# A change to a kernel

A Trainium2 kernel in raw Bass. Each change is traced through the code before it is run; then its result is given, and at the end why.

## The inputs

From the reference program:

~~~python
D_MODEL = 1024
BATCH = 1
SEQ = 256
DEPTH = 2
DN_HEADS = 8
DN_DK = 128
DN_DV = 128
DN_CONV = 4
DN_CHUNK = 64
SB_HEADS = 8
SB_DH = 64
SB_BLOCK = 128
D_FF = 3584
N_EXPERTS = 8
TOP_K = 2
MOE_BLOCK = 128
EPS = 1e-6
N_DENSE = (DEPTH + 1) // 2
N_MOE = DEPTH // 2
N_BRANCH = 2
DN_QK = DN_HEADS * DN_DK
DN_V = DN_HEADS * DN_DV
SB_W = SB_HEADS * SB_DH
_WIDTHS = (2 * DN_QK + DN_V, DN_V, DN_HEADS, DN_HEADS, SB_W, SB_W, SB_W, N_BRANCH * D_MODEL)
IN_COLS = sum(_WIDTHS)
SPLIT_AT = tuple(int(s) for s in np.cumsum(_WIDTHS)[:-1])
N_A_LAYERS = DEPTH // 2
N_B_LAYERS = DEPTH - N_A_LAYERS
D_FF_2 = 2816
RMS_EPS = 1e-6
S5_GROUP_CH = 16
S5_GROUPS = D_MODEL // S5_GROUP_CH
S5_STATE = 64
DT_MIN = 0.001
DT_MAX = 0.1
N_HEADS = 16
HEAD_DIM = D_MODEL // N_HEADS
N_KV_HEADS = 4
Q_PER_KV = N_HEADS // N_KV_HEADS
CMP_LEN = 32
CMP_STRIDE = 16
CMP_HIDDEN = 2 * HEAD_DIM
SEL_LEN = 64
SEL_TOPN = 8
WIN = 512
WIN_QB = 128
SEL_QB = 64
N_BRANCH_2 = 3
ATTN_SCALE = HEAD_DIM ** -0.5
def setup_inputs(seed=0):
    out = dict(first_inputs(seed))
    for name, value in second_inputs(seed + 1).items():
        if name != "x":
            out[name + "_2"] = value
    return out
def setup_inputs(seed=0):
    import zlib
    import numpy as np
    out = dict(_drawn_inputs(seed))
    spreads = {}
    factors = {'dn_out_norm': 4.417,
     'router_b': 4.964,
     'ffn1_norm_2': 4.886,
     'mix_norm_2': 6.028,
     'ffn2_norm_2': 5.365,
     's5_a_re_2': 64.0,
     's5_a_im_2': 2.705,
     's5_log_dt_2': 2.775,
     's5_b_re_2': 3.764,
     's5_b_im_2': 3.806,
     's5_c_re_2': 3.769,
     's5_c_im_2': 3.762,
     'kv_norm_2': 8.0,
     'k_norm_cmp_2': 36.566,
     'k_norm_slc_2': 8.0,
     'k_norm_win_2': 8.0,
     'cmp_pos_k_2': 8.0,
     'q_norm_2': 8.0,
     'cmp_pos_v_2': 8.0}
    for name, (base, spread) in spreads.items():
        noise = np.random.default_rng([zlib.crc32(name.encode()), seed]).standard_normal(out[name].shape)
        drawn = base * np.exp(spread * noise) if base else spread * noise
        out[name] = __import__('jax').numpy.asarray(drawn.astype(out[name].dtype))
    for name, factor in factors.items():
        out[name] = (out[name] * factor).astype(out[name].dtype)
    return out
~~~

## The kernel

This version passes the check below. Parts that the changes do not touch are left out, as marked.

~~~python
from contextlib import ExitStack
import concourse.bass as bass
from concourse import mybir
import numpy as np
F32 = mybir.dt.float32
U32 = mybir.dt.uint32
F32R = mybir.dt.float32r
ALU = mybir.AluOpType
ACT = mybir.ActivationFunctionType
AX = mybir.AxisListType.X
P = 128
TOK = 256
NT = TOK // P
D = 1024
KT = D // P
# ... lines 16 to 23 left out
PAIRS = 32
# ... lines 25 to 32 left out
    at, out = 0, {}
# ... lines 34 to 59 left out
UPDATED = (1, 2, 3, 4, 6, 7, 8, 10, 11)
FINAL_NORM = 4
def program(nc, A):
    ctx = ExitStack()
    with ctx:
        def sb(name, cols, dt=F32):
            return ctx.enter_context(nc.sbuf_tensor(name, [P, cols], dt))
        sems = {}
        def sem(name):
            if name not in sems:
                sems[name] = ctx.enter_context(nc.semaphore(name))
            return sems[name]
# ... lines 72 to 76 left out
        def event(name):
            for group, names in ATTENTION.items():
                if name in names:
                    return sem(group), names.index(name) + 1
        def mixer(name, l):
            for group, names in MIXER.items():
                if name in names:
                    return sem(group), l * len(names) + names.index(name) + 1
        def at(name, count, stage=0, total=None):
            return sem(name), stage * (TOTAL[name] if total is None else total) + count
# ... lines 87 to 92 left out
        WORK = 28160
        HB, FSB, FGB = WORK, WORK + 2048, WORK + 3072
        with nc.sbuf_tensor("before_gathered", [P, 8192], F32), nc.sbuf_tensor("gathered", [P, 8192], F32) as GATHERED:
            pass
        with nc.sbuf_tensor("big", [P, WORK], F32) as BIG, nc.sbuf_tensor("tail", [P, 4096], F32) as TAIL:
# ... lines 98 to 100 left out
        H = TAIL[:, 0:KT * TOK]
# ... lines 102 to 110 left out
        SM = sb("small", 1280)
        SMU = sb("small_idx", 32, U32)
        PS = ctx.enter_context(nc.psum_tensor("banks", [P, 8 * 512], F32))
        bank = [PS[:, b * 512:(b + 1) * 512] for b in range(8)]
        def view(t, off, dims, p0=0, pn=P):
            if t is BIG and off >= WORK:
                t, off = TAIL, off - WORK
            a = t if isinstance(t, bass.AP) else t[:, :]
            row = a.ap[0][0]
            return bass.AP(tensor=a.tensor, offset=a.offset + p0 * row + off, ap=[[row, pn]] + dims)
# ... lines 121 to 124 left out
        ident = con("ident")
# ... lines 126 to 131 left out
        SQ0 = HB
        EG, WT, ST = FSB, FGB, HB
        LTS, UBUF = HB, SLOT["D"]
        OD, OSB = SLOT["E"], SLOT["F"]
        ZB, VT = CONV + 2048, HB + 1024
        SP = (FSB, CONV + 5120, SBQ, SBQ + 768)
        GR, YE, YT, SELT, XW, XH, XL = 0, 2048, 4096, 6144, 16384, 22528, 23552
# ... lines 139 to 150 stand in the diff
        QB, OB, LG, PT, CPT = 0, 2048, 4096, 10240, HB
        ROW = 512
        GROUPS = 8
        SRCD, POSM, HID_A = (SRC, FSB), 384, KT2
        KCW, ROWS = 4 * NCMP, 4 * 16 - 1
# ... lines 156 to 162 left out
        def big(off, width, p0=0, pn=P):
            if off >= WORK:
                return TAIL[p0:p0 + pn, off - WORK:off - WORK + width]
            return BIG[p0:p0 + pn, off:off + width]
# ... lines 167 to 170 left out
        def half(b, t):
            return bank[b][:, t * TOK:(t + 1) * TOK]
# ... lines 173 to 241 left out
        def _(sp):
# ... lines 243 to 292 left out
            first = -(-rest // RING)
# ... lines 294 to 310 left out
        def _(pe):
# ... lines 312 to 315 left out
            def cols_unit(n, dst, kt=KT, tiles=2, src=H, rounds=0, width=TOK, src_off=0, normed=None, quarter=None):
                arrived(n, rounds)
                for t in range(tiles):
                    for k in range(kt):
                        if normed is not None and t == 0:
                            pe.wait_ge(*at("normed", k + 1, normed))
# ... lines 322 to 325 left out
                                       start=(k == 0), stop=(k == kt - 1))
                mm.then_inc(sem("unit_done"), 1)
            def norm(i, b, SQ0=SQ0):
                for t in range(KT):
                    if t % 2 == 0:
# ... lines 331 to 336 stand in the diff
                        norm(0, 7)
                    pe.wait_ge(sem("weighted"), (n + 1) * KT)
                    for t in range(2):
                        for chain in range(2):
                            mm = pe.matmul(bank[n // 2][:, 2 * (n % 2) + t:2 * (n % 2) + t + 1],
# ... lines 342 to 351 left out
            def beta_gates(l, k):
                pe.wait_ge(*at("normed", k + 1, 2 * l))
                for n in range(NT):
                    mm = pe.matmul(bank[6][:, n * 16:n * 16 + 16], H[:, k * TOK + n * P:k * TOK + (n + 1) * P],
                                   par("w_ba", 16, l * 128 + k * 16), start=(k == 0 and n == 0), stop=(k == KT - 1),
                                   skip_group_check=True)
                if k % 2:
                    mm.then_inc(sem("ba"), 1)
            def ada_later(first, count, o, col):
                pe.wait_ge(sem("ada_weighed"), (first + count) * WEIGH_OPS)
# ... lines 362 to 381 left out
            def cols_split(n, dst, room, first=None, low=HB):
                for t in range(2):
                    for k in range(KT):
                        if first is not None and t == 0 and k % 2 == 0:
                            pe.wait_ge(*at("h_low", k // 2 + 1, INPUTS[first]))
# ... lines 387 to 414 left out
            def delta(l):
# ... lines 416 to 424 left out
                for which in (1, 0):
                    for b in range(4):
# ... lines 427 to 433 left out
                        mm.then_inc(sem("kk"), 1)
# ... lines 435 to 474 left out
                def z(h):
                    p0 = 64 * (h % 2)
# ... lines 477 to 484 left out
                    pe.matmul(o[:, TOK:TOK + P], BIG[p0:p0 + 64, SBK + j + P:SBK + j + 2 * P],
                              BIG[p0:p0 + 64, SBQ + j + P:SBQ + j + 2 * P], start=True, stop=True).then_inc(sem("z_ps"), 1)
# ... lines 487 to 562 left out
            def stick(l):
                for h in range(HEADS):
                    if h % 2 == 0:
                        pe.wait_ge(*at("stick_p", h // 2 + 1, l, 4))
                    p0 = 64 * (h % 2)
# ... lines 568 to 735 left out
            def ffn_split(name, blocks, base, room):
                n, sp0, b0 = UN[name], SPLITS[name], SPLIT_BLOCKS[name]
                def step(p, i=0):
# ... lines 739 to 745 left out
                    if which < 2:
# ... lines 747 to 751 left out
                        else:
                            cols_split(n + p, lambda t: half(2 * (b % 2) + which, t), room, name if p == 0 else None)
                    else:
                        pe.wait_ge(sem("g_low"), i * 2 + (b0 + b + 1))
                        def out(o, f):
                            c = (f * KT + o) * P
                            g = (b % 2) * 512 + f * TOK
                            return product(half(4 + o // 2, o % 2), parts(w_high(room, n + p) + c, P),
                                           ring_low[r][:, c:c + P], parts(FSB + g, TOK), parts(FGB + g, TOK),
                                           p == 4 and f == 0 and o % 2 == 0, True, skip_group_check=True)
                        if p == 3 * blocks - 1:
                            if name == "ffn":
# ... lines 764 to 771 stand in the diff
                                mm = out(o, 1)
                                if o % 2 and o < KT - 1:
                                    mm.then_inc(sem("bank_out"), 1)
                        else:
                            for f in range(2):
# ... lines 777 to 798 left out
            for l in range(LAYERS):
# ... lines 800 to 812 left out
                for k in range(KT):
                    pe.wait_ge(*at("normed", k + 1, 3))
                    for n in range(NT):
                        mm = pe.matmul(bank[0][:, n * 8:n * 8 + 8], H[:, k * TOK + n * P:k * TOK + (n + 1) * P],
                                       par("router_w", 8, k * 8), start=(k == 0 and n == 0), stop=(k == KT - 1),
                                       skip_group_check=True)
# ... lines 819 to 836 left out
            for t in range(KT):
                if t % 2 == 0:
                    pe.wait_ge(*at("norm_sq", t // 2 + 1, SUMMED.index(FINAL_NORM)))
# ... lines 840 to 852 left out
            pe.wait_ge(sem("bt"), 1)
            def glu_row(k):
                pe.wait_ge(sem("y_gelu"), k + 1)
                for u in range(2):
                    n = UN["glu"] + u
                    if k == 0:
                        arrived(n)
                    for t in range(2):
                        mm = pe.matmul(half(6 + u, t), tile(n, k * 2 + t), big(YB + k * TOK, TOK), start=(k == 0 and t == 0),
                                       stop=(k == KT - 1), skip_group_check=True)
                    if k == KT - 1:
                        mm.then_inc(sem("unit_done"), 1)
            def bias_tables():
                pe.wait_ge(sem("bu_read"), KT)
                pe.matmul(bank[2][0:QH, 0:256], par("rel_bias", 16, pn=32), con("onehot", 256, 255, pn=32), start=True, stop=True)
                for n in range(NT):
                    for c in range(NCMP):
                        x = 255 + n * P - 16 * c - 31
# ... lines 871 to 902 stand in the diff
            for u in range(2, 4):
                cols_unit(UN["glu"] + u, lambda t: half(u - 2, t), src=BIG, src_off=YB)
            ffn2("ffn2_0")
            norm(8, 0)
            def turn_values(t0, o):
                for n in range(NT):
                    for m in range(2):
                        mm = pe.transpose(o[:, (n * 2 + m) * P:(n * 2 + m + 1) * P], big(KV + (t0 + m) * TOK + n * P, P), ident)
                return mm
            def kv_unit(u):
                cols_unit(UN["kv"] + u, lambda t: half(u, t), normed=None if u else 8)
# ... lines 914 to 960 left out
            def qhead(h, n):
                p0 = 64 * (h % 2)
                return BIG[p0:p0 + 64, QB + (h // 2) * TOK + n * P:QB + (h // 2) * TOK + (n + 1) * P]
            def logits(i):
                g, br = i // 2, i % 2
                pe.wait_ge(sem("q_normed"), g + 1)
                for hh in range(4):
                    h = 4 * g + hh
                    p0 = 64 * (h % 2)
                    if i:
                        pe.wait_ge(sem("logits_out"), 4 * (i - 1) + hh + 1)
                    kk = KD + br * 1024 + g * TOK
# ... lines 973 to 990 left out
            def weigh_values(i, r, hh):
                g, br = i // 2, i % 2
                h = 4 * g + hh
                p0 = 64 * (h % 2)
# ... lines 995 to 997 left out
                pe.matmul(o, big(VN + br * 512 + g * 64, 64), big(pt_at(i, hh), TOK), start=(br == 0 and hh < 2), stop=False,
                          skip_group_check=True)
                mm = pe.matmul(o1, big(VN + br * 512 + 256 + g * 64, 64), big(pt_at(i, hh) + TOK, P), start=False, stop=False,
                               skip_group_check=True)
# ... lines 1002 to 1012 left out
            for n in range(NT):
                for h in range(QH):
                    g = h // 4
                    p0 = 64 * (h % 2)
# ... lines 1017 to 1040 left out
        def _(ve):
            def lk(ins):
                link(ve, "vector_step", ins)
            def tt(out, a, b, op):
                return ve.tensor_tensor(out, a, b, op)
            def norm_v(i, scale_off, shift, dst=None, split=None, room=ROOM):
                dst = H if dst is None else dst
                def h_low(c):
# ... lines 1049 to 1051 left out
                    tt(parts(HB + c * 512, 512), H[:, c * 512:(c + 1) * 512], parts(h_high(room) + c * 512, 512).bitcast(F32),
                       ALU.subtract).then_inc(sem("h_low"), 1)
                if split is not None:
                    w_low(UN[split], SPLITS[split] + 1, room)
                if i in SUMMED:
                    ve.wait_ge(*at("norm_rs", 1, SUMMED.index(i)))
                for t in range(KT):
                    w = NSC[:, t:t + 1] if scale_off is None else par(scale_off[0], 1, scale_off[1] + t)
                    ve.scalar_tensor_tensor(dst[:, t * TOK:(t + 1) * TOK], X[:, t * TOK:(t + 1) * TOK], w, RS[:, :],
                                            ALU.mult, ALU.mult).then_inc(sem("norm_scaled" if shift else "normed"), 1)
# ... lines 1062 to 1066 left out
            def raw_low(name, room, c):
                ve.wait_ge(*at("h_high", c + 1, INPUTS[name]))
                for t in (2 * c, 2 * c + 1):
# ... lines 1070 to 1072 left out
                    if t % 2 == 0:
                        ins.then_inc(sem("normed"), 2)
# ... lines 1075 to 1080 left out
            def ffn_split_v(name, blocks, base, room, beside=None):
                n, sp0, b0 = UN[name], SPLITS[name], SPLIT_BLOCKS[name]
                rows = view(RS, 0, [[0, 2], [1, TOK]])
                def step(p, i=0):
# ... lines 1085 to 1087 left out
                    if p == 0 and name in UNSCALED:
                        w_low(n + 2, sp0 + 3, room)
                        ve.wait_ge(*at("norm_rs", 1, SUMMED.index(7 if name == "ffn2_0" else 11)))
# ... lines 1091 to 1124 left out
            def slots_low(i, q):
                ve.wait_ge(sem("x_high"), i * 84 + (q + 1))
                r = (MOE + q) % RING
                tt(ring_low[r][:, :], ring[r][:, :], parts(slot_at(q), UNIT).bitcast(F32), ALU.subtract).then_inc(sem("x_low"), 1)
# ... lines 1129 to 1199 left out
                    ins.then_inc(sem("x_new"), 1)
# ... lines 1201 to 1243 left out
                        ins.then_inc(sem("x_new"), 1)
# ... lines 1245 to 1359 left out
            for l in range(LAYERS):
# ... lines 1361 to 1435 left out
                for b in range(4):
                    x = b * 512
                    ve.wait_ge(*at("gr", b + 1, l, 4))
                    tt(chains(SLOT["B"] + x, 4), view(bank[b], 0, [[P, 4], [1, P]]), view(SM, 80 + 4 * b, [[1, 4], [0, P]]),
                       ALU.subtract).then_inc(sem("gr_read"), 1)
# ... lines 1441 to 1443 left out
                tt(SM[:, 112:128], SM[:, 96:112], SM[:, 80:96], ALU.subtract).then_inc(mixer("kd_arg", l)[0], 1)
                for b in range(4):
                    ve.wait_ge(*at("kk", b + 1, l, 8))
# ... lines 1447 to 1457 left out
                for s in range(6):
                    for q in range(4):
                        ve.wait_ge(*at("level_p", 4 * s + q + 1, l, 24))
                        inverse = big(SLOT["E" if s < 5 else "F"] + q * 512, 512)
                        tt(inverse, inverse, bank[6 + q % 2][:, :], ALU.subtract).then_inc(sem("level_t"), 1)
# ... lines 1463 to 1529 left out
                def sum_low(name, source):
                    for b in range(4):
                        ve.wait_ge(*at("h_high", b + 1, INPUTS[name]))
                        tt(parts(SUM_LOW + b * 512, 512), big(source + b * 512, 512),
                           parts(h_high(ROOM_UP) + b * 512, 512).bitcast(F32), ALU.subtract).then_inc(sem("h_low"), 1)
# ... lines 1535 to 1537 left out
                for c in range(4):
                    ve.wait_ge(*at("h_high", c // 2 * 2 + 2, INPUTS[f"osb{l}"]))
                    tt(parts(OSB + c * TOK, TOK), half(2 + c // 2, c % 2), parts(OSB_HIGH + c * TOK, TOK).bitcast(F32), ALU.subtract)                        .then_inc(sem("h_low"), 1)
# ... lines 1541 to 1555 left out
                for t in range(KT):
# ... lines 1557 to 1561 left out
                    if t % 2:
                        ins.then_inc(sem("x_new"), 1)
# ... lines 1564 to 1566 left out
                if l == 0:
                    ffn_split_v("ffn", BLK1, 0, ROOM, weigh_beside)
                    mod_later(2, bank[1][:, 0:24], 40, 24)
                    for t in range(KT):
# ... lines 1571 to 1573 left out
                        if t % 2:
                            ins.then_inc(sem("x_new"), 1)
# ... lines 1576 to 1581 left out
                tt(view(SM, 48, [[1, 2]]), view(SM, 17, [[8, 2]]), view(SM, 16, [[8, 2]]), ALU.subtract).then_inc(sem("route_arg"), 1)
# ... lines 1583 to 1628 left out
            def ffn2(name, l, last=False):
# ... lines 1630 to 1636 left out
                elif name in UNSCALED:
# ... lines 1638 to 1642 left out
                done_blocks += BLK2
                for b in range(4):
                    x_ready(b, name, BLK2, 1 + ("ffn1_0", "ffn2_0", "ffn1_1", "ffn2_1").index(name))
                    ve.scalar_tensor_tensor(X[:, b * 512:(b + 1) * 512], bank[4 + b][:, :], 0.5, X[:, b * 512:(b + 1) * 512],
                                            ALU.mult, ALU.add).then_inc(sem("result" if last else "x_new"), 1)
# ... lines 1648 to 1656 stand in the diff
                    lk(tt(table(TS, n), table(TS, 0), cw, ALU.mult))
                if 1 in phases:
                    lk(tt(t1, table(TS, 0), sw, ALU.mult))
                    lk(tt(table(TC, n), table(TC, n), t1, ALU.subtract))
                if 2 in phases:
                    lk(tt(t1, table(TC, 0), sw, ALU.mult))
# ... lines 1663 to 1680 stand in the diff
                    if p == 8:
                        ve.wait_ge(sem("final_rs"), 1)
                    t = p - 8
                    ve.scalar_tensor_tensor(X[:, t * TOK:(t + 1) * TOK], X[:, t * TOK:(t + 1) * TOK], par("final_norm", 1, t), LNB[:, :],
                                            ALU.mult, ALU.mult).then_inc(sem("normed"), 1)
                if p > 3:
                    s5_tables(p)
                    return
# ... lines 1689 to 1694 stand in the diff
                def bc(off):
                    return view(SM, off, [[1, 32], [0, 16]], p0, 64)
                def dst(off):
                    return view(BIG, off + 16 * g, [[32, 32], [1, 16]], p0, 64)
                tmp = [view(BIG, S5TMP + i * 512, [[16, 32], [1, 16]], p0, 64) for i in range(2)]
                zro, zio = 768 + 96, 768 + 128
                if p % 2 == 0:
                    tt(dst(BBX), src(0), bc(zro), ALU.mult)
                    tt(tmp[0], src(1), bc(zio), ALU.mult)
                    tt(dst(BBX + 1024), src(1), bc(zro), ALU.mult)
                    lk(tt(tmp[1], src(0), bc(zio), ALU.mult))
                    tt(dst(BBX), dst(BBX), tmp[0], ALU.subtract)
                    lk(tt(dst(BBX + 1024), dst(BBX + 1024), tmp[1], ALU.add))
                else:
# ... lines 1709 to 1754 stand in the diff
            lk(ve.tensor_copy(BIG[0:QH, BTAB + 127:BTAB + 383], bank[2][0:QH, 0:256]))
            ve.nop().then_inc(event("bias_tab")[0], 1)
            for n in range(NT):
                tt(view(BIG, CB + n * QH * NCMP, [[NCMP, QH], [1, NCMP]]), view(bank[3], n * QH * NCMP, [[1, QH], [QH, NCMP]]),
                   view(CON, CC["cmp_add"] + n * NCMP, [[0, QH], [1, NCMP]]), ALU.add)
            w_low(UN["ffn2_0"], SPLITS["ffn2_0"] + 1, ROOM2["ffn2_0"])
            for b in range(4):
                ve.wait_ge(sem("glu_sig"), b + 1)
                lk(tt(big(SLOT["D"] + b * 512, 512), big(SLOT["D"] + b * 512, 512), big(YB + b * 512, 512), ALU.mult))
                tt(X[:, b * 512:(b + 1) * 512], X[:, b * 512:(b + 1) * 512], big(SLOT["D"] + b * 512, 512), ALU.add)\
                    .then_inc(sem("x_new"), 1)
# ... lines 1766 to 1898 left out
            ve.nop().then_inc(event("cmp_arg")[0], 1)
            for i in range(GROUPS):
                if i + 2 < GROUPS:
                    logits_out(i + 2)
                if i == 0:
# ... lines 1904 to 1912 left out
                    ve.nop().then_inc(event("cmp_p")[0], 1)
# ... lines 1914 to 1919 left out
            for b in range(4):
                ve.wait_ge(sem("unit_done"), UN["w_o"] + b + 1)
                tt(X[:, b * 512:(b + 1) * 512], X[:, b * 512:(b + 1) * 512], bank[b][:, :], ALU.add).then_inc(sem("x_new"), 1)
# ... lines 1923 to 1929 left out
        def _(se):
            act = se.activation
            def lk(ins):
                link(se, "scalar_step", ins)
            def w_hi(n, room, i=0, done=1):
                se.wait_ge(sem(f"loaded{n % RING}"), i * 16 + 16 * (n // RING + 1))
                se.wait_ge(sem("unit_done"), i * RING + (n - done))
                act(parts(w_high(room, n), UNIT), ring[n % RING][:, :], ACT.Copy).then_inc(sem("w_high"), 1)
            def ffn_split_s(name, blocks, base, room):
                n, b0 = UN[name], SPLIT_BLOCKS[name]
                def step(p, i=0):
# ... lines 1941 to 1952 left out
                    if which == 1:
                        se.wait_ge(sem("gated"), i * 2 + (base + b + 1))
                        act(parts(FSB + g, 512), FG[:, g:g + 512], ACT.Copy).then_inc(sem("g_high"), 1)
# ... lines 1956 to 1964 left out
            def norm_raw(i, name, room):
                if name != "ffn2_0":
                    w_hi(UN[name], room)
                for c in range(4):
                    se.wait_ge(*at("x_new", c + 1, UPDATED.index(i)))
# ... lines 1970 to 1977 left out
                se.wait_ge(*at("norm_sum", 1, SUMMED.index(i)))
# ... lines 1979 to 2007 left out
                            bias=MOD[:, l * 48 + part * 8 + t:l * 48 + part * 8 + t + 1]).then_inc(sem("normed"), 1)
# ... lines 2009 to 2036 left out
            def slots_expert_s(i, e):
                units = 3 * BLK1 * EXPERTS
                for b in range(BLK1):
# ... lines 2040 to 2046 left out
                    act(turned(FSB, b), bank[6 + b % 2][:, 0:TOK], ACT.Copy).then_inc(sem("x_turned_high"), 1)
# ... lines 2048 to 2100 left out
            se.nop().then_inc(sem("evac"), 6)
            norms = 0
            for l in range(LAYERS):
# ... lines 2104 to 2106 left out
                def evacuate(p, dst):
# ... lines 2108 to 2111 left out
                    act(dst, bank[u % RING][:, :], ACT.Copy).then_inc(sem("evac"), 1)
# ... lines 2113 to 2129 left out
                for p in range(12, PROJECTIONS):
# ... lines 2131 to 2133 left out
                    if l and p == 13:
# ... lines 2135 to 2138 left out
                        se.nop().then_inc(sem("s5_trig"), 1)
# ... lines 2140 to 2160 left out
                se.nop().then_inc(mixer("decay_exp", l)[0], 1)
                for b in range(4):
                    se.wait_ge(*at("kk", 5 + b, l, 8))
                    act(big(SLOT["A"] + b * 512, 512), bank[b][:, :], ACT.Copy).then_inc(sem("qk_out"), 1)
                for b in range(4):
                    se.wait_ge(*at("lt", b + 1, l, 4))
                    act(big(SLOT["C"] + b * 512, 512), bank[4 + b][:, :], ACT.Copy).then_inc(sem("lt_out"), 1)
                for s in range(6):
                    for q in range(4):
                        se.wait_ge(*at("level_u", 4 * s + q + 1, l, 24))
                        act(big(UBUF + q * 512, 512), bank[q][:, :], ACT.Copy).then_inc(sem("level_uc"), 1)
                        se.wait_ge(*at("level_turned", 4 * s + q + 1, l, 24))
                        act(big(SLOT["F"] + q * 512, 512), bank[4 + q % 2][:, :], ACT.Copy).then_inc(sem("level_f"), 1)
# ... lines 2174 to 2192 left out
                act(big(WT + 512, 512), bank[3][:, :], ACT.Copy, scale=-1.0).then_inc(mixer("w_neg", l)[0], 1)
# ... lines 2194 to 2210 left out
                def sum_high(b, source):
                    act(parts(h_high(ROOM_UP) + b * 512, 512), big(source + b * 512, 512), ACT.Copy).then_inc(sem("h_high"), 1)
# ... lines 2213 to 2219 left out
                for c in range(4):
                    act(parts(OSB_HIGH + c * TOK, TOK), half(2 + c // 2, c % 2), ACT.Copy).then_inc(sem("h_high"), 1)
# ... lines 2222 to 2234 left out
                for b in range(4):
# ... lines 2236 to 2239 left out
                    act(parts(HN_HIGH + b * 512, 512), bank[4 + b][:, :], ACT.Copy).then_inc(sem("hn_high"), 1)
# ... lines 2241 to 2256 left out
                done_blocks += BLK2
            ffn2("ffn1_0")
            norms += 1
            norm_s(norms)
            norms += 1
# ... lines 2262 to 2275 stand in the diff
            se.preload_act_table_set("sigmoid_and_others")
            for u in range(4):
                if u == 3:
                    w_hi(UN["ffn2_0"], ROOM2["ffn2_0"])
                se.wait_ge(sem("unit_done"), UN["glu"] + u + 1)
# ... lines 2281 to 2299 left out
            act(big(HID_A, 256, 0, ROWS), bank[6][0:ROWS, 0:256], ACT.Gelu_apprx_tanh).then_inc(event("hid")[0], 1)
# ... lines 2301 to 2308 left out
            def exps(i):
# ... lines 2310 to 2317 left out
                se.nop().then_inc(sem("row_exp"), 1)
# ... lines 2319 to 2345 left out
        def _(po):
            def lk(ins):
                link(po, "pool_step", ins)
# ... lines 2349 to 2351 left out
            po.memset(EPSB[:, 1:2], float(-0.5 * np.log(P))).then_inc(sem("eps_set"), 1)
            def ada_load(n):
                s, w, _ = ada_slot(n)
                po.dma_start(w, A["wall"][FIRST + n]).then_inc(sem(f"ada_loaded{s}"), 16)
            for n in range(MIX_UNITS):
                if n < 2:
                    po.wait_ge(sem("unit_done"), FIRST)
                else:
                    po.wait_ge(sem("ada_weighed"), (n if n > 9 else n - 1) * WEIGH_OPS)
                ada_load(n)
            for l in range(LAYERS):
                for s in range(6):
                    for q in range(4):
                        if s:
                            po.wait_ge(*at("level_u", 4 * (s - 1) + q + 1, l, 24))
                        else:
                            po.wait_ge(*at("lt_out", q + 1, l, 4))
                        po.tensor_tensor(view(BIG, LTS + q * 512, [[P, 4], [1, P]]), view(BIG, SLOT["C"] + q * 512, [[P, 4], [1, P]]),
                                         view(CON, CC["level"] + (s + 1) * P, [[0, 4], [1, P]]), ALU.mult).then_inc(sem("level_mask"), 1)
                if l == 0:
                    for n in range(MIX_UNITS, LATER):
                        if n < MIX_UNITS + 4:
                            po.wait_ge(*at("x_new", 4, UPDATED.index(1)))
                        else:
                            po.wait_ge(sem("ada_weighed"), (n - 3) * WEIGH_OPS)
                        ada_load(n)
            po.wait_ge(*at("x_new", 4, UPDATED.index(FINAL_NORM)))
            for i, name in enumerate(("b_re", "b_im", "c_re", "c_im")):
# ... lines 2380 to 2385 stand in the diff
            po.wait_ge(*event("k_normed"))
            for br, t0 in enumerate((4, 8)):
                for g in range(4):
                    s0 = 64 * (g % 2)
                    for d0 in (0, 64):
                        po.dma_start(BIG[d0:d0 + 64, KD + br * 1024 + g * TOK:KD + br * 1024 + (g + 1) * TOK],
                                     BIG[s0:s0 + 64, KV + (t0 + g // 2) * TOK:KV + (t0 + g // 2 + 1) * TOK]).then_inc(sem("k_dup"), 16)
def laid_out(inputs):
# ... lines 2394 to 2407 left out
    at = 0
# ... lines 2409 to 2481 left out
    def first(w):
# ... lines 2483 to 2536 left out
~~~

## The check

Each version is built for the chip and then run in the instruction-level simulator with its race detector on. The run must end, and the outputs must be finite and agree with the reference within bounds. A version can fail by a data race, a semaphore race, a deadlock, NaN or inf, wrong values, a read of memory that it has not written, or a refusal by the build. The simulator fills memory that was never written with NaN and refuses most reads of bytes that still belong to an earlier tile. The race detector takes semaphore waits and drains, with what follows from them, as order. Queue order serves between TensorE's matmuls and transposes, except in the row-tile case below; on another engine it does not order a compute instruction's write after an earlier compute instruction's read, whatever the distance. It also counts as data races, when nothing orders them, two engines on one PSUM bank and 32-partition quadrant, reads included; two matmuls from different row tiles of one tiling mode into one bank and quadrant; and two Pool instructions in which different Q7 cores both read or both write the same 16 partitions, the cores being counted from each operand's start partition. A wait on an engine's compute instruction covers its earlier compute instructions. Most reads of SBUF or PSUM bytes last written under another tensor's name are refused, padding included.

## Change 1, to the kernel above

~~~diff
--- before.py
+++ after.py
@@ -139,12 +139,15 @@
         GD, HN_HIGH, HN_LOW, SEL, SELG, SLOTS = YE, YT, YE, 24576, FSB, 26624
         ACC = 0
         FIRST_IS, SECOND_IS, GATE, MASK, PLACE, COUNT, SLOT_GATE = 56, 72, 88, 104, 128, 144, 146
-        TC, TS, S5P, BBX, BBT, CX, PT1 = 0, 8192, 16384, 18432, 20480, 22528, 25600
-        S5RAW, S5TMP = TC + 6144, TS + 6144
-        VR, VI, YR, YI, YB = 25600, 26624, BBX, BBX + 1024, S5P
-        D_DIAG, MAG = 27648, 256
+        PAIRS = TOK // 2
+        TC, TS, CX, CL, BBX, S5P, LBX, BBT, PT1 = 0, 4096, 8192, 11264, 14336, 16384, 18432, 20480, 25600
+        S5RAW, S5TMP = BBT + 2048, BBT + 4096
+        VR, VI, YR, YI, YB = 24576, 25088, 25600, 26112, S5P
+        CB_DIAG, D_DIAG, MAG = 26624, 27648, 256
+        LAM_RE, LAM_IM, MAG2 = 768, 800, 832
         def rot(k):
-            return (TC + (k - 1) * 1024, TS + (k - 1) * 1024, FSB, FGB) if k else (YB, YB + 1024, FSB, FGB)
+            at_c = (TC + (k - 1) * 512, TS + (k - 1) * 512) if k else (YB + 1024, YB + 1536)
+            return at_c + (FSB, FSB + 512)
         KV, W1, SRC, KSQ, KRS, KT2 = 0, 3072, 11264, 13824, 14848, 15872
         KD, VN, BTAB, CB, BT, CP = 16896, 18944, 19968, 20352, 20832, 24928
         GT, KC, VC = 27700, 27800, 27864
@@ -331,6 +334,10 @@
                         pe.wait_ge(*at("norm_sq", t // 2 + 1, SUMMED.index(i)))
                     mm = pe.matmul(half(b, 0), ones, big(SQ0 + t * TOK, TOK), start=(t == 0), stop=(t == KT - 1))
                 mm.then_inc(sem("norm_sum"), 1)
+            def turn_matrices(k, o):
+                for q, area in enumerate((BBX, BBX + 1024, LBX, LBX + 1024)):
+                    mm = pe.transpose(o[:, q * P:(q + 1) * P], big(area + k * P, P), ident)
+                return mm
             def ada():
                 for n in range(FIRST):
                     if n == 2:
@@ -764,8 +771,8 @@
                                 ada_later(MIX_UNITS, 12, bank[1], 0)
                             if name == "ffn1_0":
                                 pe.wait_ge(sem("bb"), 1)
-                                for c in range(2 * KT):
-                                    turned_b = pe.transpose(bank[c // 4][:, (c % 4) * P:(c % 4 + 1) * P], big(BBX + c * P, P), ident)
+                                for c in range(4):
+                                    turned_b = turn_matrices(c, bank[c])
                                 turned_b.then_inc(sem("bt_ps"), 1)
                             for o in range(KT):
                                 out(o, 0)
@@ -871,32 +878,62 @@
                         mm = pe.matmul(bank[3][:, (n * NCMP + c) * QH:(n * NCMP + c + 1) * QH], con("onehot", P, x, pn=32),
                                        par("rel_bias", 16, pn=32), start=True, stop=True)
                 mm.then_inc(event("bias_ps")[0], 1)
-            for k in range(KT + 2):
-                if k < KT:
-                    pe.wait_ge(*at("normed", k + 1, 6))
-                    if k:
-                        pe.wait_ge(sem("bu_read"), k)
-                    for i in range(2):
+            def every_other(k, odd, p0=0, pn=P):
+                return view(BIG, HB + k * TOK + odd, [[2, PAIRS]], p0, pn)
+            def pair_inputs(k):
+                pe.wait_ge(*at("normed", k + 1, 6))
+                if k:
+                    pe.wait_ge(sem("bu_read"), k)
+                if k > 3:
+                    pe.wait_ge(sem("bt"), k - 1)
+                for q in range(2):
+                    for odd in range(2):
                         for j in range(4):
-                            mm = pe.matmul(half(j, i), BIG[32 * j:32 * j + 32, BBT + i * 1024 + k * P:BBT + i * 1024 + (k + 1) * P],
-                                           H[32 * j:32 * j + 32, k * TOK:(k + 1) * TOK], start=True, stop=True)
-                    mm.then_inc(sem("bu"), 1)
+                            c = BBT + k * 512 + (1 - odd) * 256 + q * P
+                            mm = pe.matmul(bank[j][:, q * PAIRS:(q + 1) * PAIRS], BIG[32 * j:32 * j + 32, c:c + P],
+                                           every_other(k, odd, 32 * j, 32), start=(odd == 0), stop=(odd == 1),
+                                           skip_group_check=True)
+                mm.then_inc(sem("bu"), 1)
+            def pair_outputs(k):
+                o = bank[4]
+                pe.wait_ge(sem("rotated"), k + 1)
+                if k:
+                    pe.wait_ge(sem("y_gelu"), k)
+                pe.wait_ge(sem("s5_scalar"), 2 * k + 2)
+                pe.wait_ge(sem("bt"), 2 if k < 4 else 3)
+                pe.matmul(o[:, 0:TOK], big(D_DIAG + k % 4 * P, P), view(BIG, HB + k * TOK, [[1, 2], [2, PAIRS]]),
+                          start=True, stop=False, skip_group_check=True)
+                pe.matmul(o[:, 0:PAIRS], big(CB_DIAG + k * P, P), every_other(k, 0), start=False, stop=False, skip_group_check=True)
+                for q, c in enumerate((0, 2, 2, 1)):
+                    for odd in range(2):
+                        for j in range(4):
+                            pr = 4 * k + j
+                            n = PAIRS if odd else PAIRS - 1
+                            mm = pe.matmul(o[32 * j:32 * j + 32, TOK - n:TOK] if odd else o[32 * j:32 * j + 32, 1:PAIRS],
+                                           big((CX if odd else CL) + c * 1024 + pr * 32, 32),
+                                           big(rot(k)[q] + j * PAIRS, n), start=False, stop=(q == 3), skip_group_check=True)
+                mm.then_inc(sem("y_ps"), 1)
+            def input_to_output(k0, o):
+                for i in range(4):
+                    for q in range(2):
+                        c = (k0 + i) * P
+                        mm = pe.matmul(o[:, i * P:(i + 1) * P], big(BBX + q * 1024 + c, P), big(CX + q * 2048 + c, P),
+                                       start=(q == 0), stop=(q == 1))
+                return mm
+            pair_inputs(0)
+            input_to_output(0, bank[5]).then_inc(sem("bt_ps"), 1)
+            pair_inputs(1)
+            for k in range(1, KT + 1):
+                pair_outputs(k - 1)
+                if k + 1 < KT:
+                    pair_inputs(k + 1)
+                if k < 5:
+                    pe.wait_ge(sem("bt"), k + 1)
+                    if k == 1:
+                        input_to_output(4, bank[6])
+                    turn_matrices(k + 3, bank[5]).then_inc(sem("bt_ps"), 1)
                 if k > 1:
-                    kk = k - 2
-                    pe.wait_ge(sem("rotated"), kk + 1)
-                    if kk > 1:
-                        pe.wait_ge(sem("y_gelu"), kk - 1)
-                    pe.wait_ge(sem("s5_scalar"), 2 * kk + 2)
-                    pe.matmul(bank[4 + kk % 2][:, 0:TOK], big(D_DIAG + kk % 4 * P, P), H[:, kk * TOK:(kk + 1) * TOK],
-                              start=True, stop=False, skip_group_check=True)
-                    for j in range(4):
-                        pr = 4 * kk + j
-                        for q, c in enumerate((0, 2, 2, 1)):
-                            mm = pe.matmul(bank[4 + kk % 2][32 * j:32 * j + 32, 0:TOK], big(CX + c * 1024 + pr * 32, 32),
-                                           big(rot(kk)[q] + j * TOK, TOK), start=False, stop=(q == 3), skip_group_check=True)
-                    mm.then_inc(sem("y_ps"), 1)
-                    if kk:
-                        glu_row(kk - 1)
+                    glu_row(k - 2)
                 if k == KT:
                     bias_tables()
             glu_row(KT - 1)
@@ -1648,9 +1685,9 @@
             def s5_double(k, pairs, first=0, phases=(0, 1, 2)):
                 n = 2 ** k
                 def table(area, c):
-                    return view(BIG, area + first * TOK + c, [[TOK, pairs], [1, n]])
-                cw = view(SM, 512 + 32 * k + first, [[1, pairs], [0, n]])
-                sw = view(SM, 256 + 32 * k + first, [[1, pairs], [0, n]])
+                    return view(BIG, area + first * PAIRS + c, [[PAIRS, pairs], [1, n]])
+                cw = view(SM, 512 + 32 * (k + 1) + first, [[1, pairs], [0, n]])
+                sw = view(SM, 256 + 32 * (k + 1) + first, [[1, pairs], [0, n]])
                 t1 = view(BIG, PT1, [[n, pairs], [1, n]])
                 if 0 in phases:
                     tt(table(TC, n), table(TC, 0), cw, ALU.mult)
@@ -1663,18 +1700,45 @@
                     lk(tt(table(TS, n), table(TS, n), t1, ALU.add))
             def s5_tables(p):
                 if p == 4:
-                    ve.memset(view(BIG, TC, [[TOK, 32], [1, 1]]), 1.0)
-                    lk(ve.memset(view(BIG, TS, [[TOK, 32], [1, 1]]), 0.0))
+                    ve.memset(view(BIG, TC, [[PAIRS, 32], [1, 1]]), 1.0)
+                    lk(ve.memset(view(BIG, TS, [[PAIRS, 32], [1, 1]]), 0.0))
                     for k in range(2):
                         s5_double(k, 32)
                 elif p < 8:
                     s5_double(p - 3, 32)
-                elif p < 29:
+                elif p < 17:
                     for part in (2 * p - 16, 2 * p - 15):
                         piece, phase = divmod(part, 3)
-                        k = 5 if piece < 2 else 6 if piece < 6 else 7
+                        k = 5 if piece < 2 else 6
                         pairs = 512 >> k
-                        s5_double(k, pairs, (piece - (0, 2, 6)[k - 5]) * pairs, (phase,))
+                        s5_double(k, pairs, (piece - (0, 2)[k - 5]) * pairs, (phase,))
+                elif p < 23:
+                    stepped(p - 17)
+            def stepped(i):
+                lre, lim = (view(SM, c, [[1, 32], [0, 32]]) for c in (LAM_RE, LAM_IM))
+                bre, bim, lbre, lbim = (view(BIG, c, [[32, 32], [1, 32]]) for c in (BBX, BBX + 1024, LBX, LBX + 1024))
+                c0, c2, l0, l1, l2 = (view(BIG, c, [[32, 32], [1, 32]]) for c in (CX, CX + 2048, CL, CL + 1024, CL + 2048))
+                t = view(BIG, S5TMP, [[32, 32], [1, 32]])
+                if i == 0:
+                    lk(tt(t, bim, lim, ALU.mult))
+                    lk(tt(lbre, bre, lre, ALU.mult))
+                elif i == 1:
+                    lk(tt(lbre, lbre, t, ALU.subtract))
+                    lk(tt(t, bre, lim, ALU.mult))
+                elif i == 2:
+                    lk(tt(lbim, bim, lre, ALU.mult))
+                    lk(tt(lbim, lbim, t, ALU.add))
+                    ve.nop().then_inc(sem("bb"), 1)
+                elif i == 3:
+                    lk(tt(t, c2, lim, ALU.mult))
+                    lk(tt(l0, c0, lre, ALU.mult))
+                elif i == 4:
+                    lk(tt(l0, l0, t, ALU.add))
+                    lk(tt(t, c0, lim, ALU.mult))
+                    lk(ve.tensor_scalar(l1, l0, -1.0, None, ALU.mult))
+                else:
+                    lk(tt(l2, c2, lre, ALU.mult))
+                    lk(tt(l2, l2, t, ALU.subtract))
             def s5_matrices(p):
                 g = p // 2
                 if 8 <= p < 16:
@@ -1689,6 +1753,9 @@
                 if p == 0:
                     ve.wait_ge(sem("s5_here"), 64)
                     ve.wait_ge(sem("s5_zero"), 2)
+                    tt(SM[:, LAM_RE:LAM_RE + 32], SM[:, 192:224], SM[:, 512:544], ALU.mult)
+                    tt(SM[:, LAM_IM:LAM_IM + 32], SM[:, 192:224], SM[:, 256:288], ALU.mult)
+                    tt(SM[:, MAG2:MAG2 + 32], SM[:, 192:224], SM[:, 192:224], ALU.mult)
                 p0 = 64 * g
                 def src(i):
                     return view(BIG, S5RAW + i * 512, [[16, 32], [1, 16]], p0, 64)
@@ -1709,46 +1776,40 @@
                     ve.tensor_copy(dst(CX), src(2))
                     ve.tensor_scalar(dst(CX + 1024), src(2), -1.0, None, ALU.mult)
                     lk(ve.tensor_scalar(dst(CX + 2048), src(3), -1.0, None, ALU.mult))
-                if p == 3:
-                    ve.nop().then_inc(sem("bb"), 1)
             ffn2("ffn1_0", 0)
             ve.wait_ge(sem("bt_ps"), 1)
             for b in range(4):
                 ins = ve.tensor_copy(big(BBT + b * 512, 512), bank[b][:, :])
             lk(ins)
             ve.nop().then_inc(sem("bt"), 1)
-            lk(ve.memset(view(SM, MAG, [[TOK, 4], [1, 1]]), 0.0))
+            lk(ve.memset(view(SM, MAG, [[PAIRS, 4], [1, 1]]), 0.0))
             norm_v(norms, ("mix_norm", 0), False)
             norms += 1
             for k in range(KT):
                 ve.wait_ge(sem("bu"), k + 1)
-                a, b = (YR, YI) if k < 3 else rot(k - 2)[:2]
-                if 0 < k < 3:
-                    ve.wait_ge(sem("rotated"), k)
-                if k >= 3:
-                    ve.wait_ge(sem("y_ps"), k - 1)
+                if k:
                     ve.wait_ge(sem("scanned"), k)
-                both = view(PS, 0, [[TOK, 2], [512, 4], [1, TOK]])
-                c, s = (view(BIG, area + k * 1024, [[0, 2], [TOK, 4], [1, TOK]]) for area in (TC, TS))
-                tt(view(BIG, VR, [[1024, 2], [TOK, 4], [1, TOK]]), both, c, ALU.mult)
-                tt(view(BIG, a, [[b - a, 2], [TOK, 4], [1, TOK]]), both, s, ALU.mult).then_inc(sem("bu_read"), 1)
+                both = view(PS, 0, [[PAIRS, 2], [512, 4], [1, PAIRS]])
+                c, s = (view(BIG, area + k * 512, [[0, 2], [PAIRS, 4], [1, PAIRS]]) for area in (TC, TS))
+                tt(view(BIG, VR, [[512, 2], [PAIRS, 4], [1, PAIRS]]), both, c, ALU.mult)
+                tt(view(BIG, FGB, [[512, 2], [PAIRS, 4], [1, PAIRS]]), both, s, ALU.mult).then_inc(sem("bu_read"), 1)
                 ve.wait_ge(sem("bu_read"), k + 1)
-                tt(big(VR, 1024), big(VR, 1024), big(b, 1024), ALU.add)
-                lk(tt(big(VI, 1024), big(VI, 1024), big(a, 1024), ALU.subtract))
-                if k >= 3:
+                tt(big(VR, 512), big(VR, 512), big(FGB + 512, 512), ALU.add)
+                lk(tt(big(VI, 512), big(VI, 512), big(FGB, 512), ALU.subtract))
+                if k:
                     ve.wait_ge(sem("rotated"), k)
                 ve.wait_ge(sem("s5_scalar"), 2 * k + 1)
-                ve.tensor_tensor_scan(big(YR, 1024), SM[:, MAG:MAG + 1024], big(VR, 1024), 0.0, ALU.mult, ALU.add)
-                ve.tensor_tensor_scan(big(YI, 1024), SM[:, MAG:MAG + 1024], big(VI, 1024), 0.0, ALU.mult, ALU.add)\
+                ve.tensor_tensor_scan(big(YR, 512), SM[:, MAG:MAG + 512], big(VR, 512), 0.0, ALU.mult, ALU.add)
+                ve.tensor_tensor_scan(big(YI, 512), SM[:, MAG:MAG + 512], big(VI, 512), 0.0, ALU.mult, ALU.add)\
                     .then_inc(sem("scanned"), 1)
                 ve.wait_ge(sem("scanned"), k + 1)
-                c, s = (view(BIG, area + k * 1024, [[0, 2], [1, 1024]]) for area in (TC, TS))
-                y = view(BIG, YR, [[1024, 2], [1, 1024]])
+                c, s = (view(BIG, area + k * 512, [[0, 2], [1, 512]]) for area in (TC, TS))
+                y = view(BIG, YR, [[512, 2], [1, 512]])
                 to = rot(k)
-                tt(view(BIG, to[0], [[to[1] - to[0], 2], [1, 1024]]), c, y, ALU.mult)
+                tt(view(BIG, to[0], [[to[1] - to[0], 2], [1, 512]]), c, y, ALU.mult)
                 if k:
                     ve.wait_ge(sem("y_ps"), k)
-                tt(view(BIG, to[2], [[1024, 2], [1, 1024]]), s, y, ALU.mult).then_inc(sem("rotated"), 1)
+                tt(view(BIG, FSB, [[512, 2], [1, 512]]), s, y, ALU.mult).then_inc(sem("rotated"), 1)
             ve.wait_ge(sem("rotated"), KT)
             ve.wait_ge(*event("bias_ps"))
             lk(ve.memset(BIG[0:QH, BTAB:BTAB + 384], NEG))
@@ -2262,14 +2323,29 @@
             se.wait_ge(sem("bt"), 1)
             def s5_gelu(k):
                 se.wait_ge(sem("y_ps"), k + 1)
-                act(big(YB + k * TOK, TOK), bank[4 + k % 2][:, 0:TOK], ACT.Gelu_apprx_tanh).then_inc(sem("y_gelu"), 1)
+                act(view(BIG, YB + k * TOK, [[1, 2], [2, PAIRS]]), view(bank[4], 0, [[PAIRS, 2], [1, PAIRS]]),
+                    ACT.Gelu_apprx_tanh).then_inc(sem("y_gelu"), 1)
+            def s5_blocks(k0, b):
+                for j in range(4):
+                    ins = act(view(BIG, CB_DIAG + k0 * P + 32 * j, [[P, 4], [1, 32]], 32 * j, 32),
+                              view(bank[b], 32 * j, [[P, 4], [1, 32]], 32 * j, 32), ACT.Copy)
+                return ins
             for k in range(KT):
+                if k > 1:
+                    s5_gelu(k - 2)
                 if k:
                     se.wait_ge(sem("scanned"), k)
-                act(view(SM, MAG + 1, [[TOK, 4], [1, TOK - 1]]), view(SM, 192 + 4 * k, [[1, 4], [0, TOK - 1]]), ACT.Copy)\
-                    .then_inc(sem("s5_scalar"), 1)
-                if k > 1:
-                    s5_gelu(k - 2)
+                act(view(SM, MAG + 1, [[PAIRS, 4], [1, PAIRS - 1]]), view(SM, MAG2 + 4 * k, [[1, 4], [0, PAIRS - 1]]), ACT.Copy)                    .then_inc(sem("s5_scalar"), 1)
+                if k < 5:
+                    se.wait_ge(sem("bt_ps"), k + 2)
+                    if k == 0:
+                        se.wait_ge(sem("s5_zero"), 3)
+                        ins = s5_blocks(0, 5)
+                    else:
+                        if k == 1:
+                            s5_blocks(4, 6)
+                        ins = act(big(BBT + (k + 3) * 512, 512), bank[5][:, :], ACT.Copy)
+                    ins.then_inc(sem("bt"), 1)
                 act(big(D_DIAG + k % 4 * P, P), ident, ACT.Copy, scale=par("s5_d", 1, k)).then_inc(sem("s5_scalar"), 1)
             s5_gelu(KT - 2)
             s5_gelu(KT - 1)
@@ -2380,6 +2456,8 @@
                 po.dma_start(big(S5RAW + i * 512, 512), A[name]).then_inc(sem("s5_here"), 16)
             po.memset(big(BBX, 2048), 0.0).then_inc(sem("s5_zero"), 1)
             po.memset(big(CX, 3072), 0.0).then_inc(sem("s5_zero"), 1)
+            po.wait_ge(*at("x_new", 4, UPDATED.index(6)))
+            po.memset(big(CB_DIAG, 1024), 0.0).then_inc(sem("s5_zero"), 1)
             po.wait_ge(sem("y_gelu"), KT)
             for i, name in enumerate(("w1_k", "w1_v")):
                 po.dma_start(big(W1 + i * 4096, 4096), A[name]).then_inc(sem("w1_here"), 16)
~~~

### Trace

**Step 1. The hunks, in order.**
1. Layout: local `PAIRS = 128`; TC, TS, CX, CL, BBX, S5P, LBX, BBT, S5RAW, S5TMP, VR..YI and CB_DIAG are placed; SM columns 768–863 are named LAM_RE, LAM_IM, MAG2; `rot` changes.
2. `turn_matrices`: four transposes into one bank.
3. ffn1_0's last unit: `turn_matrices(0..3)` into banks 0–3.
4. PE loop: `pair_inputs`, `pair_outputs`, `input_to_output`; banks 0–6; semaphores bu, bt, bt_ps, y_ps.
5. VE tables: 128 columns per pair, coefficients one doubling further, new `stepped`, which moves `bb`.
6. p = 0: LAM and MAG2 written in SM.
7. VE scan loop at half width; temporaries in FGB.
8. ACT: gelu from bank 4, `s5_blocks`, copies from bank 5, MAG from MAG2, `bt` increments.
9. Pool: memset of CB_DIAG, third `s5_zero`.

**Step 2. Do the areas overlap?**
TC 0–4096, TS –8192, CX –11264, CL –14336, BBX –16384, S5P –18432, LBX –20480, BBT –24576 (8×512), VR 24576, VI 25088, YR 25600, YI 26112–26624, CB_DIAG –27648, D_DIAG –28160 = WORK. S5RAW 22528–24576 lies in BBT's chunks 4–7, which ACT writes only after `bt` 1. S5TMP 24576–25600 lies under VR/VI, and PT1 25600–26112 under YR. `stepped`'s `t` takes 32×32 = 1024 words, exactly S5TMP. During ffn1_0 the old version wrote 0–16384, 18432–20480 and 22528–26112; the new writes stay inside those ranges. The hidden split room therefore gains no new neighbour during ffn1_0. CB_DIAG is cleared only after `x_new` of stage 6.

**Step 3. Does the local `PAIRS` break another use?**
The module has `PAIRS = 32`; the assignment makes the name local to all of `program`. A hidden use there meaning 32 would break. The printed pre-change code in `program` writes 32 literally (`[[TOK, 32], [1, 1]]`, `[1, 32]`). Left-out lines cannot be judged, and no printed line fails.

**Step 4. SM cells.**
MAG now covers 256–768 (4×128), so MAG2 at 832–863 survives the MAG writes. zro is 864 and zio 896, so LAM and MAG2 end just below. Earlier users of 768–863 are left out. Coefficients reach 512+32·7+32 = 768 and 256+32·7+32 = 512, the columns the old k = 7 read. LAM is written at p = 0 and read at p = 17, with many `lk` links between.

**Step 5. Table building.**
p = 4 does k = 0, 1; p = 5–7 does k = 2–4; p = 8–16 gives parts 0–17, pieces 0–5: two of 16 pairs at k = 5, four of 8 at k = 6. That ends at 128 columns. Temporary t1 is at most 512 words. Column 1 uses the angle at SM 544, twice theta, right for a step of two tokens.

**Step 6. `stepped`, p = 17–22.**
λB: lbre = bre·lre − bim·lim; lbim = bim·lre + bre·lim. With c0 = Cre and c2 = −Cim, l0 = c0·lre + c2·lim = Re(λC), l1 = −l0, l2 = c2·lre − c0·lim = −Im(λC). Each reuse of `t` is preceded by an `lk`. `bb` is raised at p = 19, after LBX is linked; PE's wait sits at the last unit. CL finishes at p = 22, and PE reaches it through the later `rotated` wait.

**Step 7. Is the recurrence right?**
X_m = λ²X_{m−1} + λB·u_{2m} + B·u_{2m+1}. In `pair_inputs`, odd tokens use offset 0 (B) and even ones 256 (λB), matching the order BBX, BBX+1024, LBX, LBX+1024. Odd outputs take CX with all 128 columns at 128–255. Even outputs take CL with 127 columns at 1–127, i.e. X_{m−1}, plus CB on even tokens. `input_to_output` sums B_re·c0 + B_im·c2, whose layout is [input channel, output channel], as a stationary operand needs. Off-diagonal blocks are not copied; zeros come from the memset. Gelu scatters halves back with `[[1, 2], [2, PAIRS]]`. The q order (0, 2, 2, 1) matches c·yr, c·yi, s·yr, s·yi from `rot`.

**Step 8. PSUM flags.**
In `pair_inputs`, q = 1's start clears bank j's bits after q = 0's group has ended, so its data stay. The Trainium skill's PSUM page says only bits are cleared. Each row tile j has its own bank j, so different row tiles do not meet. In bank 4 the D_DIAG start covers all 256 columns and four quadrants; later matmuls add there. Moving stride 2 in H is a legal free step.

**Step 9. `bt` and `bt_ps` by hand.**
bt: VE 1; ACT k = 0..4 gives 2..6, after ACT's `se.wait_ge(sem("bt"), 1)`, so the two incrementers are ordered. bt_ps: 1 from ffn1_0, 2 from CB in bank 5, then 3..6. ACT waits k+2. `pair_inputs(4)` waits bt 3, set after chunk 4 is copied at ACT k = 1; `pair_inputs(7)` waits 6, chunk 7. `turn_matrices` in bank 5 waits bt k+1, the previous reader. Bank 6 is read by ACT before bt 3; PE waits bt 3 at k = 2 before `glu_row(0)` writes it. `pair_outputs` waits bt 2 for k < 4, 3 after, matching both block copies.

**Step 10. Deadlock?**
k = 1: `pair_outputs(0)` needs rotated 1, s5_scalar 2, bt 2; ACT k = 0 needs bt_ps 2, issued earlier. `pair_inputs(2)` needs bu_read 2, which VE gives after scanned 1. ACT k = 1 needs bt_ps 3, which PE issues without gelu. Middle, PE k = 4: `pair_outputs(3)` needs y_gelu 3, ACT's gelu(2) at its k = 4, after bt_ps 5, issued at PE k = 3. Last: `pair_outputs(7)` needs y_gelu 7, gelu(6) after ACT's loop, which needs y_ps 7 from `pair_outputs(6)`. No cycle appears.

**Step 11. Reuse in the VE loop.**
VR is rewritten after scanned k; FGB's reads are covered by `lk`; YR is rewritten after rotated k. rot(k) overwrites table block k−1, last read by the tt behind rotated k. FSB waits y_ps k; FGB is apart at FSB+1024. rot(0) at YB+1024 is read before y_ps 1, and gelu(4) writes there after y_ps 5. MAG is rewritten after scanned k and scanned after s5_scalar 2k+1. D_DIAG slot k%4 is rewritten behind gelu(k−2). The bank 4 rewrite waits y_gelu k.

**Step 12. Pool and later overlays.**
ACT waits `s5_zero` 3 before block copies, and PE inherits it by bt. W1 is loaded after y_gelu 8, past PE and VE reads of TC, TS and CX. BTAB and CB overwrite LBX and BBT after `bias_ps`, past all `pair_inputs`.

**Step 13. Weighing.**
No printed line yields a fault. The riskiest new access is ACT's and PE's sharing of banks 5 and 6, closed by `pe.wait_ge(sem("bt"), k + 1)`. What remains is hidden: `PAIRS` uses and SM 768–863. The forecast is a pass.

Verdict before the run: it passes the check (chance of passing: 77 in 100).

### Result

The version passed the check. It also gave the right result on a Trainium2 chip.

## Why change 1 passed

A near version failed with a data race:

~~~text
PsumBankConflict: PSUM bank conflict (core 0): PE WRITE(banks) and the earlier PE WRITE(banks) both use PSUM bank 0, partitions 0-31, and nothing orders them: the earlier instruction is PE instruction #13064 and engine PE is only synchronized with PE instructions through #13063. PSUM collision: two Tensor Engine matmuls from different row tiles (stationary operands at SBUF partitions 0 and 32, tiling mode 32x128) write the same PSUM bank quadrant (partitions 0-127 and 0-127) without ordering. The PE array runs different row tiles of one tiling mode concurrently; on trn2 this is NRT error 1004 (PSUM_COLLISION) at 4 or more fp32 columns per matmul and silently wrong sums at 1-2 columns.
[cut]
~~~

From that version to this one (the hunks that bear on the fault; 3 others are left out):

~~~diff
--- before.py
+++ after.py
@@ -887,20 +886,20 @@
                     pe.wait_ge(sem("bu_read"), k)
                 if k > 3:
-                    pe.wait_ge(sem("bt"), k - 2)
+                    pe.wait_ge(sem("bt"), k - 1)
                 for q in range(2):
                     for odd in range(2):
                         for j in range(4):
                             c = BBT + k * 512 + (1 - odd) * 256 + q * P
-                            mm = pe.matmul(bank[q][:, j * PAIRS:(j + 1) * PAIRS], BIG[32 * j:32 * j + 32, c:c + P],
-                                           every_other(k, odd, 32 * j, 32), start=(odd == 0 and j == 0), stop=(odd == 1),
+                            mm = pe.matmul(bank[j][:, q * PAIRS:(q + 1) * PAIRS], BIG[32 * j:32 * j + 32, c:c + P],
+                                           every_other(k, odd, 32 * j, 32), start=(odd == 0), stop=(odd == 1),
                                            skip_group_check=True)
                 mm.then_inc(sem("bu"), 1)
             def pair_outputs(k):
-                o = bank[4 + k % 2]
+                o = bank[4]
                 pe.wait_ge(sem("rotated"), k + 1)
-                if k > 1:
-                    pe.wait_ge(sem("y_gelu"), k - 1)
+                if k:
+                    pe.wait_ge(sem("y_gelu"), k)
                 pe.wait_ge(sem("s5_scalar"), 2 * k + 2)
-                pe.wait_ge(sem("bt"), 2 + min(k, 3))
+                pe.wait_ge(sem("bt"), 2 if k < 4 else 3)
                 pe.matmul(o[:, 0:TOK], big(D_DIAG + k % 4 * P, P), view(BIG, HB + k * TOK, [[1, 2], [2, PAIRS]]),
                           start=True, stop=False, skip_group_check=True)
@@ -1789,8 +1790,8 @@
                 if k:
                     ve.wait_ge(sem("scanned"), k)
-                both = view(PS, 0, [[512, 2], [1, 512]])
-                c, s = (view(BIG, area + k * 512, [[0, 2], [1, 512]]) for area in (TC, TS))
-                tt(view(BIG, VR, [[512, 2], [1, 512]]), both, c, ALU.mult)
-                tt(view(BIG, FGB, [[512, 2], [1, 512]]), both, s, ALU.mult).then_inc(sem("bu_read"), 1)
+                both = view(PS, 0, [[PAIRS, 2], [512, 4], [1, PAIRS]])
+                c, s = (view(BIG, area + k * 512, [[0, 2], [PAIRS, 4], [1, PAIRS]]) for area in (TC, TS))
+                tt(view(BIG, VR, [[512, 2], [PAIRS, 4], [1, PAIRS]]), both, c, ALU.mult)
+                tt(view(BIG, FGB, [[512, 2], [PAIRS, 4], [1, PAIRS]]), both, s, ALU.mult).then_inc(sem("bu_read"), 1)
                 ve.wait_ge(sem("bu_read"), k + 1)
                 tt(big(VR, 512), big(VR, 512), big(FGB + 512, 512), ALU.add)
@@ -1803,4 +1804,5 @@
                     .then_inc(sem("scanned"), 1)
                 ve.wait_ge(sem("scanned"), k + 1)
+                c, s = (view(BIG, area + k * 512, [[0, 2], [1, 512]]) for area in (TC, TS))
                 y = view(BIG, YR, [[512, 2], [1, 512]])
                 to = rot(k)
~~~

The place most likely to break is `pair_inputs`. It issues matmuls whose stationary operands start at partitions `32 * j`, so the four j are four row tiles writing all 128 output partitions. The line that keeps it right is `bank[j][:, q * PAIRS:(q + 1) * PAIRS]`: each row tile has its own bank, and both q and both parities stay in that tile's bank.

The near version wrote `bank[q][:, j * PAIRS:(j + 1) * PAIRS]`. There the four row tiles shared bank 0 for q = 0. Its message names bank 0 and stationary partitions 0 and 32 in tiling mode 32x128: likely j = 0 and j = 1 of q = 0. The columns differed, but that is no protection: the check's rule and the Trainium skill's PSUM page both count bank and quadrant. TensorE queue order does not serve across row tiles of one tiling mode in one bank and quadrant.

The vector reader follows the new layout with `view(PS, 0, [[PAIRS, 2], [512, 4], [1, PAIRS]])`, and `c, s` is viewed again flat for the rotation. Later writers of banks 2 and 3 from row tile 0, in `bias_tables`, come behind `pe.wait_ge(sem("bu_read"), KT)`, which follows the reader of the last pair inputs. The next `pair_inputs` rewrites bank j only after `pe.wait_ge(sem("bu_read"), k)`.

The trace in hindsight. The forecast was right. Step 8 decided it: "Each row tile j has its own bank j, so different row tiles do not meet" is what the near run shows to matter. Step 13 ranked banks 5 and 6 as riskiest; steps 9 and 10 recount correctly (bt 1 to 6, bt_ps 1 to 6). Step 8 did not treat `bias_tables`, whose 32-partition operands enter banks 2 and 3; the `bu_read` wait covers that. Steps 3 and 4 rested on left-out lines (other uses of `PAIRS`, earlier users of SM 768 to 863). Step 5's "twice theta" also needs an unprinted table. The pass settles these doubts for this run.

To carry over. When a change splits a contraction into 32-partition row tiles of one tiling mode, check that each row tile's matmuls write a bank or quadrant of their own, or are ordered by a wait or an explicit drain; disjoint columns of one bank and quadrant do not suffice.
